# A change to a kernel

A Trainium2 kernel in Tile for eight cores. Each change is traced through the code before it is run; then its result is given, and at the end why.

## The inputs

From the reference program:

~~~python
D_MODEL = 1024
BATCH = 1
SEQ = 512
DEPTH = 2
CHUNK = 64
N_A_LAYERS = DEPTH // 2
N_B_LAYERS = DEPTH - N_A_LAYERS
POOL_WINDOWS = (2, 4, 8, 16)
N_POOL_GROUPS = len(POOL_WINDOWS)
POOL_GROUP_DIM = D_MODEL // N_POOL_GROUPS
HEAD_DIM = 64
N_HEADS = D_MODEL // HEAD_DIM
N_KV_HEADS = N_HEADS // 8
GROUP = N_HEADS // N_KV_HEADS
WINDOW = 128
WINDOW_CHUNKS = WINDOW // CHUNK
ROPE_THETA = 10000.0
N_EXPERTS = 32
TOP_K = 4
D_FF = D_MODEL // 4
EXPERT_BLOCK = 512
SWIGLU_LIMIT = 7.0
SWIGLU_ALPHA = 1.702
LN_EPS = 1e-5
DEEPNORM_ALPHA = (2.0 * DEPTH) ** 0.25
DEEPNORM_BETA = (8.0 * DEPTH) ** -0.25
kernel_name = "yoco_pool_swa_sink_moe_deepnorm_trunk"
_drawn_inputs = setup_float32
def setup_float32(seed: int = 0) -> dict:
    key = jax.random.key(0)
    ks = jax.random.split(key, 24)
    f32 = jnp.float32
    D = D_MODEL
    sd = D ** -0.5
    nrm = lambda k, shape, s: jax.random.normal(k, shape, f32) * s
    kv_dim = N_KV_HEADS * HEAD_DIM
    w_k = nrm(ks[10], (D, kv_dim), sd)
    w_v = nrm(ks[11], (D, kv_dim), sd * DEEPNORM_BETA)
    return {
        "x": nrm(ks[0], (BATCH, SEQ, D), 1.0),
        "c": nrm(ks[1], (BATCH, D), 1.0),
        "w_ada": nrm(ks[2], (DEPTH, D, 6 * D), sd),
        "b_ada": nrm(ks[3], (DEPTH, 6 * D), 0.01),
        "ln_g": 1.0 + nrm(ks[4], (DEPTH, 2, D), 0.05),
        "ln_b": nrm(ks[5], (DEPTH, 2, D), 0.01),
        "pool_w": nrm(ks[6], (N_A_LAYERS, N_POOL_GROUPS, POOL_GROUP_DIM, POOL_GROUP_DIM),
                       POOL_GROUP_DIM ** -0.5 * DEEPNORM_BETA),
        "pool_scale": 1.0 + nrm(ks[7], (N_A_LAYERS, D), 0.1),
        "w_kv_ada": nrm(ks[8], (D, 2 * D), sd),
        "b_kv_ada": nrm(ks[9], (2 * D,), 0.01),
        "w_kv": jnp.concatenate([w_k, w_v], axis=1),
        "w_q": nrm(ks[12], (N_B_LAYERS, D, N_HEADS * HEAD_DIM), sd),
        "w_o": nrm(ks[13], (N_B_LAYERS, N_HEADS * HEAD_DIM, D),
                    (N_HEADS * HEAD_DIM) ** -0.5 * DEEPNORM_BETA),
        "sinks": nrm(ks[14], (N_B_LAYERS, N_HEADS), 0.5),
        "w_router": nrm(ks[15], (DEPTH, D, N_EXPERTS), sd),
        "b_router": nrm(ks[16], (DEPTH, N_EXPERTS), 0.01),
        "w_up": nrm(ks[17], (DEPTH, N_EXPERTS, D, 2 * D_FF), sd),
        "b_up": nrm(ks[18], (DEPTH, N_EXPERTS, 2 * D_FF), 0.01),
        "w_down": nrm(ks[19], (DEPTH, N_EXPERTS, D_FF, D), D_FF ** -0.5 * DEEPNORM_BETA),
        "b_down": nrm(ks[20], (DEPTH, N_EXPERTS, D), 0.01),
    }
def setup_float32(seed=0):
    import zlib
    import numpy as np
    out = dict(_drawn_inputs(seed))
    spreads = {}
    factors = {'b_ada': 2.686,
     'b_kv_ada': 33.487,
     'sinks': 8.0,
     'b_router': 2.999,
     'b_up': 8.0,
     'b_down': 7.217}
    for name, (base, spread) in spreads.items():
        noise = np.random.default_rng([zlib.crc32(name.encode()), seed]).standard_normal(out[name].shape)
        drawn = base * np.exp(spread * noise) if base else spread * noise
        out[name] = __import__('jax').numpy.asarray(drawn.astype(out[name].dtype))
    for name, factor in factors.items():
        out[name] = (out[name] * factor).astype(out[name].dtype)
    return out
def setup_inputs():
    return {k: jnp.asarray(v).astype(jnp.bfloat16) for k, v in setup_float32(0).items()}
~~~

## The kernel

This version passes the check below. Parts that the changes do not touch are left out, as marked.

~~~python
from contextlib import ExitStack
import ml_dtypes
import numpy as np
import concourse.bass as bass
from concourse import mybir
BF = mybir.dt.bfloat16
F32 = mybir.dt.float32
U32 = mybir.dt.uint32
ALU = mybir.AluOpType
ACT = mybir.ActivationFunctionType
AX = mybir.AxisListType
G8 = [list(range(8))]
C8 = ("core_a", "core_b", "hbm")
ALPHA = 4.0 ** 0.25
EPS = 1e-5
WINS = (2, 4, 8, 16)
def input_shard_spec():
    return {
        "c": (None, C8),
        "w_ada": (None, C8, None),
        "w_kv_ada": (C8, None),
        "w_up": (None, C8, None, None),
        "b_up": (None, C8, None),
        "w_down": (None, C8, None, None),
    }
def _f32cols(a):
    return np.ascontiguousarray(a.astype(np.float32)).view(ml_dtypes.bfloat16)
def _static_pack():
    out = np.zeros((128, 1872), ml_dtypes.bfloat16)
    out[:, 0:128] = np.eye(128)
    for m in range(128):
        out[m + 32 if m % 64 < 32 else m - 32, 128 + m] = 1.0
    out[:, 256:320] = _f32cols(np.tile(np.arange(32, dtype=np.float32), (128, 1)))
    out[:, 320:576] = np.arange(256, 0, -1)
# ... lines 35 to 46 left out
def _core_pack():
    out = np.zeros((8, 128, 1024), ml_dtypes.bfloat16)
    band = np.zeros((2, 128, 4, 2, 64), np.float32)
    for v in range(2):
        for g, w in enumerate(WINS):
            for t in range(64):
                cnt = min(t + 1, w) if v == 0 else w
                base = t if v == 0 else 16 + t
                for j in range(cnt):
                    band[v, base - j, g, 0, t] += 1.0 / cnt
# ... lines 57 to 62 left out
    for r in range(8):
        out[r, :, 0:512] = band[min(r, 1)].reshape(128, 512)
        rope = np.zeros((128, 2, 64), np.float32)
        for m in range(128):
            sgn = -1.0 if m % 64 < 32 else 1.0
            rope[m, 0] = cos[r * 64:(r + 1) * 64, m % 32]
            rope[m, 1] = sgn * sin[r * 64:(r + 1) * 64, m % 32]
# ... lines 70 to 74 left out
def kernel(tc, ins, outs):
# ... lines 76 to 79 left out
    with ExitStack() as st:
        cp = st.enter_context(tc.tile_pool(name="const", bufs=1))
        wp = st.enter_context(tc.tile_pool(name="wts", bufs=1))
        sp = st.enter_context(tc.tile_pool(name="work", bufs=1))
        rp = st.enter_context(tc.tile_pool(name="rot", bufs=1))
        r2 = st.enter_context(tc.tile_pool(name="rot2", bufs=2))
        st.enter_context(tc.manual_schedule(engines={mybir.EngineType.SP, mybir.EngineType.Pool}))
        pp = st.enter_context(tc.tile_pool(name="psum", bufs=5, space=bass.MemoryType.PSUM))
        pa = st.enter_context(tc.tile_pool(name="pacc", bufs=1, space=bass.MemoryType.PSUM))
        def ps(shape=(128, 512), dt=F32):
            return pp.tile(list(shape), dt, tag="ps", name="ps")
        acc = [pa.tile([128, 512], F32, name=f"acc{i}") for i in range(3)]
        turn = [0]
        def region():
            turn[0] += 1
            return acc[turn[0] % 3][:]
        def allgather(dst, src, pat, then=None, **sizes):
            with tc.collective(replica_groups=G8, shared_outs=[dst], sems=1) as cc:
                inc = cc.remote_dma_broadcast_einops(dst, src, remote_sem=cc.sems[0], repeat=pat, sizes=sizes or None)
                if then:
                    then()
                cc.wait_inc(cc.sems[0], inc, acquire=[dst])
        def pair(ends, how, pat, **sizes):
            with tc.collective(replica_groups=G8, shared_outs=[d for d, _ in ends], sems=2) as cc:
                incs = [cc.remote_dma_broadcast_einops(d, s_, remote_sem=cc.sems[i], sizes=sizes or None, **{how: pat}) for i, (d, s_) in enumerate(ends)]
                for i, (d, _) in enumerate(ends):
                    cc.wait_inc(cc.sems[i], incs[i], acquire=[d])
        def alltoall(dst, src, pat, **sizes):
            with tc.collective(replica_groups=G8, shared_outs=[dst], sems=1) as cc:
                inc = cc.remote_dma_broadcast_einops(dst, src, remote_sem=cc.sems[0], rearrange=pat, sizes=sizes or None)
                cc.wait_inc(cc.sems[0], inc, acquire=[dst])
        def load(dst, src, eng=None):
            (eng or nc.sync).dma_start(out=dst, in_=src)
        def gate(ap):
            load(gt[0:1, 0:8], ap)
        gt = cp.tile([1, 8], F32, name="gt")
        warm = cp.tile([128, 1], F32, name="warm")
        nc.vector.memset(warm[:], 0.0)
        nc.scalar.activation(warm[:], warm[:], ACT.Tanh)
        c_sb = cp.tile([128, 1], BF, name="c_sb")
        load(c_sb[:], ins["c"].rearrange("o p -> p o"))
        wada0 = sp.tile([128, 5120], BF, tag="hT", name="wada", bufs=2)
        load(wada0[:, 0:2048], ins["w_ada"][0, :, 1024:3072])
        vr1 = cp.tile([112, 128], BF, name="vr1")
        load(vr1[0:96, :], ins["b_ada"].rearrange("l (j f) -> (l j) f", f=128), nc.scalar)
        load(vr1[96:112, :], ins["b_kv_ada"].rearrange("(j f) -> j f", f=128), nc.scalar)
        vr2 = cp.tile([72, 128], BF, name="vr2")
# ... lines 127 to 129 left out
        Wg = sp.tile([128, 4, 2, 256], BF, tag="P", name="Wg")
# ... lines 131 to 134 left out
        xpool = rp.tile([80, 1024], BF, tag="z", name="xpool")
        load(xpool[:], ins["x"][0, bass.ds(nc.s_assert_within(pid * 64 - 16 + is0 * 16, 0, 432), 80), :])
        kcf = cp.tile([128, 512], F32, name="kcf")
        kc = kcf[:].bitcast(BF)
        load(kcf[:], k_core[bass.ds(pid, 1), :, :].rearrange("o p f -> (o p) f"))
        kstf = cp.tile([128, 936], F32, name="kstf")
        kst = kstf[:].bitcast(BF)
        load(kstf[:], k_st[:, :], nc.scalar)
        sinkt = cp.tile([128, 4, 2], BF, name="sinkt")
# ... lines 144 to 146 left out
        wr = cp.tile([128, 2, 8, 32], BF, name="wr")
        brt = cp.tile([1, 2, 32], BF, name="brt")
        bupr = cp.tile([128, 2, 512], BF, name="bupr")
# ... lines 150 to 155 left out
        def load_up(l, es):
            for e in es:
                t = wp.tile([128, 8, 512], BF, tag="wup", name="wup", bufs=8)
                load(t[:], ins["w_up"][l, e].rearrange("(k p) f -> p k f", p=128))
                wup[l].append(t)
        def load_dn(l, es):
            for e in es:
                t = wp.tile([128, 2, 1024], BF, tag="wdn", name="wdn", bufs=4)
                load(t[:], ins["w_down"][l, e].rearrange("(k p) f -> p k f", p=128))
                wdn[l].append(t)
        bdn = cp.tile([32, 2, 1024], BF, name="bdn")
        wkv = wp.tile([128, 8, 256], BF, name="wkv")
        wkvs = wp.tile([128, 8, 128], BF, name="wkvs")
        wq, wo = [], []
        def loads1():
            load(bupr[0:4], ins["b_up"].rearrange("l e f -> e l f"))
            load_up(0, (0,))
        def load_qo(lst, nm, hf):
            w_ = wp.tile([128, 4, 1024], BF, tag="wup", name="wup", bufs=8)
            load(w_[:], ins[nm][0, hf * 512:(hf + 1) * 512, :].rearrange("(k p) n -> p k n", p=128))
            lst.append(w_)
        def loads2():
            load_up(0, (1, 2, 3))
            load_dn(0, range(4))
            load(wkv[:], ins["w_kv"].rearrange("(k p) n -> p k n", p=128))
            for hf in range(2):
                load_qo(wq, "w_q", hf)
                load_qo(wo, "w_o", hf)
        def loads3():
            load_up(1, (2, 3))
            load_dn(1, range(4))
# ... lines 187 to 190 left out
        prefix = kst[:, 832:1344].rearrange("p (a m) -> p a m", a=4)
        iota = kst[:, 1344:1856]
        slotno = kst[:, 1864:1870].bitcast(F32)
        ropet = kc[:, 512:768].bitcast(F32).rearrange("p (a t) -> p a t", a=2)
        masks = kc[:, 768:1024]
        ones = cp.tile([32, 128], BF, name="ones")
        nc.vector.memset(ones[:], 1.0)
        onesd = cp.tile([128, 128], F32, name="onesd")
        nc.vector.memset(onesd[:], 1.0 / 1024)
        onesr = cp.tile([1, 64], F32, name="onesr")
        nc.vector.memset(onesr[:], 1.0)
        onesb = cp.tile([128, 128], BF, name="onesb")
        nc.vector.memset(onesb[:], 1.0 / 1024)
        onesf = cp.tile([128, 128], F32, name="onesf")
        nc.vector.memset(onesf[:], 1.0)
        identf = cp.tile([128, 128], F32, name="identf")
        seven = cp.tile([128, 2], F32, name="seven")
        nc.vector.memset(seven[:, 0:1], 7.0)
        nc.vector.memset(seven[:, 1:2], 0.851 * 7.0)
        one16 = cp.tile([128, 16], F32, name="one16")
        nc.vector.memset(one16[:], 1.0)
        Wt = cp.tile([128, 20], BF, name="Wt")
        nc.vector.memset(Wt[:], 0.0)
        nhalf = cp.tile([64, 1], F32, name="nhalf")
        nc.vector.memset(nhalf[:], -0.5)
        bd = cp.tile([128, 2, 2, 128], BF, name="bd")
        nc.gpsimd.memset(bd[:], 0.0)
        vaug = cp.tile([128, 2, 65], BF, name="vaug")
# ... lines 219 to 221 left out
        cf = cp.tile([128, 4], F32, name="cf")
        nc.scalar.activation(cf[:, 0:1], c_sb[:], ACT.Tanh, scale=0.5)
        nc.vector.tensor_scalar(out=cf[:, 1:2], in0=cf[:, 0:1], scalar1=0.5, scalar2=0.5, op0=ALU.mult, op1=ALU.add)
        nc.vector.tensor_mul(cf[:, 2:3], cf[:, 1:2], c_sb[:])
        chl = cp.tile([128, 2], BF, name="chl")
        nc.vector.tensor_copy(chl[:, 0:1], cf[:, 2:3])
        nc.vector.tensor_sub(chl[:, 1:2], cf[:, 2:3], chl[:, 0:1])
        adac = cp.tile([128, 112], F32, name="adac")
        def ada_part(ws, nm, after=None):
# ... lines 231 to 237 left out
            src = cp.tile([128, n], F32, name="adas" + nm)
            with tc.issue_after(after.ins) if after else ExitStack():
                red = nc.vector.tensor_reduce(out=src[:], in_=p[:], op=ALU.add, axis=AX.X)
            allp = rp.tile([128, 8, n], F32, tag="zc" if nm == "C" else "adag" + nm, name="adag")
            return src, allp, red
        def ada(ws, nm, then=None):
            src, allp, _ = ada_part(ws, nm)
            allgather(allp[:], src[:], "R p f -> S p R f", then)
            return allp
        def ada_sum(allp, c0):
            n = allp.shape[2]
            nc.vector.tensor_reduce(out=adac[:, c0:c0 + n], in_=allp[:].rearrange("p r n -> p n r"), op=ALU.add, axis=AX.X)
            nc.vector.tensor_add(adac[:, c0:c0 + n], adac[:, c0:c0 + n], vcol[:, c0:c0 + n])
        def lng(l, i):
            return vcol[:, 112 + (l * 2 + i) * 8:112 + (l * 2 + i) * 8 + 8]
        def lnb(l, i):
            return vcol[:, 144 + (l * 2 + i) * 8:144 + (l * 2 + i) * 8 + 8]
        def bc(col):
            return col.unsqueeze(2).to_broadcast([128, 8, 64])
        def v3(t):
            return t.rearrange("p (k t) -> p k t", k=8)
        def col(nm):
            return cp.tile([128, 8], F32, name=nm)
        wada1 = [sp.tile([128, 3072], BF, tag="YT", name="wada1"), sp.tile([128, 3072], BF, tag="PT_", name="wada2"),
                 sp.tile([128, 2048], BF, tag="hT", name="wada3", bufs=2)]
        def rest_of_ada():
            load(wada0[:, 2048:5120], ins["w_ada"][0, :, 3072:6144], nc.gpsimd)
            load(wr[:], ins["w_router"].rearrange("l (k p) e -> p l k e", p=128), nc.gpsimd)
            load(brt[:], ins["b_router"][:, :].unsqueeze(0), nc.gpsimd)
            load(wada1[0][:], ins["w_ada"][1, :, 0:3072], nc.gpsimd)
        gA = ada([wada0[:, 0:2048]], "A", rest_of_ada)
        vcol = cp.tile([128, 184], F32, name="vcol")
# ... lines 270 to 284 left out
        pT = cp.tile([128, 8, 64], BF, name="pT")
        ax = rp.tile([128, 8, 64], F32, tag="base", name="base")
# ... lines 287 to 300 left out
        def warm_pe(n):
            t = ps()
            for _ in range(n):
                nc.tensor.matmul(t[:], lhsT=ident, rhs=kst[:, 0:512], start=True, stop=True)
        def residual(pm, gate_col, ax):
            z = rp.tile([128, 8, 64], F32, tag="z", name="z")
            p, pr = [ps((64, 1)), ps((64, 1))], ps((128, 64))
            for hf in range(2):
                hs = slice(hf * 4, hf * 4 + 4)
                nc.vector.tensor_mul(z[:, hs, :], pm[:, hs, :], gate_col[:, hs].unsqueeze(2).to_broadcast([128, 4, 64]))
                nc.vector.tensor_add(z[:, hs, :], z[:, hs, :], ax[:, hs, :])
                stats(z[:, hs, :], hf, p, pr)
            return z, p, pr
        def stats(zh, hf, p, pr):
            sq = r2.tile([128, 4, 64], F32, tag="sq", name="sq")
            nc.scalar.activation(sq[:], zh, ACT.Square)
            st = r2.tile([128, 2, 64], F32, tag="st", name="st")
            nc.vector.tensor_reduce(out=st[:, 0, :], in_=zh.rearrange("p k t -> p t k"), op=ALU.add, axis=AX.X)
            nc.vector.tensor_reduce(out=st[:, 1, :], in_=sq[:].rearrange("p k t -> p t k"), op=ALU.add, axis=AX.X)
            for c in range(2):
                nc.tensor.matmul(p[c][:], lhsT=st[:, c, :], rhs=onesd[:, 0:1], start=(hf == 0), stop=(hf == 1))
            nc.tensor.matmul(pr[:], lhsT=onesd[:], rhs=st[:, 0, :], start=(hf == 0), stop=(hf == 1))
        def rstd_of(z, p, pr):
            v = rp.tile([64, 4], F32, tag="vv", name="vv")
# ... lines 325 to 327 left out
            rs = rp.tile([64, 1], F32, tag="rstd", name="rstd")
            nc.gpsimd.tensor_tensor(out=rs[:], in0=v[:, 3:4], in1=nhalf[:], op=ALU.pow)
            zc = rp.tile([128, 8, 64], F32, tag="zc", name="zc")
            if isinstance(z, list):
                mean = rp.tile([128, 64], F32, tag="mean", name="mean")
                nc.scalar.copy(mean[:], pr[:])
            with tc.issue_after(var.ins):
                if isinstance(z, list):
                    for hf in range(2):
                        nc.vector.tensor_sub(zc[:, hf * 4:hf * 4 + 4, :], z[hf][:], mean[:].unsqueeze(1).to_broadcast([128, 4, 64]))
                else:
                    nc.vector.tensor_sub(zc[:], z[:], pr[:].unsqueeze(1).to_broadcast([128, 8, 64]))
            return zc, v, rs
        def normalized(zc, rs, after=None):
            dg = rp.tile([64, 64], F32, tag="dg", name="dg")
            nc.vector.tensor_scalar_mul(dg[:], ident[0:64, 0:64], rs[:])
            p3 = ps((128, 1, 64))
            nc.tensor.matmul(p3[:, 0, :], lhsT=onesf[0:64], rhs=dg[:], start=True, stop=True)
            xh = rp.tile([128, 8, 64], F32, tag="xh", name="xh")
            with tc.issue_after(after.ins) if after else ExitStack():
                nc.vector.tensor_mul(xh[:], zc[:], p3[:].to_broadcast([128, 8, 64]))
            return xh
        def layernorm(z, p, pr):
            zc, _, rs = rstd_of(z, p, pr)
            return normalized(zc, rs)
        def affine(dst, xh, A, B, split=0, rows=False):
            for k in range(8):
                o = dst[:, k % 4, k // 4, :] if rows else dst[:, k, :]
                if k < split:
                    nc.scalar.activation(o, xh[:, k, :], ACT.Identity, scale=A[:, k:k + 1], bias=B[:, k:k + 1])
                else:
                    nc.vector.tensor_scalar(out=o, in0=xh[:, k, :], scalar1=A[:, k:k + 1], scalar2=B[:, k:k + 1], op0=ALU.mult, op1=ALU.add)
        def AB(sh, sc, l, i, nm):
            A, B, s1 = col("A" + nm), col("B" + nm), col("S" + nm)
            nc.vector.tensor_scalar_add(s1[:], sc, 1.0)
            nc.vector.tensor_mul(A[:], s1[:], lng(l, i))
            nc.vector.tensor_mul(B[:], s1[:], lnb(l, i))
            nc.vector.tensor_add(B[:], B[:], sh)
            return A, B
        def resid(xh, l, i):
            base = rp.tile([128, 8, 64], F32, tag="base", name="base")
            ga, ba = gab[l, i]
            nc.gpsimd.tensor_mul(base[:], xh[:], bc(ga[:]))
            nc.gpsimd.tensor_add(base[:], base[:], bc(ba[:]))
            return base
        def router_weights(l, A, B):
            wra = rp.tile([128, 8, 32], F32, tag="wra", name="wra")
            nc.vector.tensor_mul(wra[:], wr32[:, l], A[:].unsqueeze(2).to_broadcast([128, 8, 32]))
            t = rp.tile([128, 2, 32], F32, tag="rt", name="rt")
            wrb = rp.tile([128, 8, 32], F32, tag="wrx", name="wrx")
# ... lines 378 to 380 left out
            p = ps((64, 2, 32))
            nc.tensor.matmul(p[:], lhsT=onesf[:, 0:64], rhs=t[:], start=True, stop=False)
            nc.tensor.matmul(p[:, 1, :], lhsT=onesr[:], rhs=br32[:, l, :], start=False, stop=True)
            sr = rp.tile([64, 2, 32], F32, tag="wrb", name="sr")
            nc.scalar.mul(sr[:, 1, :], p[:, 1, :], -1.0)
            nc.scalar.copy(sr[:, 0, :], p[:, 0, :])
            return wra, sr
        def router_sums(z, wra):
            p = ps((64, 32))
            for k in range(8):
                nc.tensor.matmul(p[:], lhsT=z[:, k, :], rhs=wra[:, k, :], start=(k == 0), stop=(k == 7))
            return p
        def route(p, sr, v, rs):
            lg = rp.tile([64, 32], F32, tag="lg", name="lg")
            nc.vector.scalar_tensor_tensor(out=lg[:], in0=sr[:, 0, :], scalar=v[:, 0:1], in1=p[:], op0=ALU.mult, op1=ALU.subtract)
            nc.vector.scalar_tensor_tensor(out=lg[:], in0=lg[:], scalar=rs[:], in1=sr[:, 1, :], op0=ALU.mult, op1=ALU.add)
            v8 = rp.tile([64, 8], F32, tag="v8", name="v8")
            i8 = rp.tile([64, 8], U32, tag="i8", name="i8")
            nc.vector.max(v8[:], lg[:])
            nc.vector.max_index(i8[:], v8[:], lg[:])
            nm = rp.tile([64, 1], F32, tag="nm", name="nm")
            nc.vector.tensor_scalar_mul(nm[:], v8[:, 0:1], -1.0)
            e4 = rp.tile([64, 4], F32, tag="e4", name="e4")
            sm = rp.tile([64, 2], F32, tag="sm", name="sm")
            nc.scalar.activation(e4[:], v8[:, 0:4], ACT.Exp, bias=nm[:], accum_out=sm[:, 0:1])
            i4 = rp.tile([64, 4], F32, tag="i4", name="i4")
            picked = nc.vector.tensor_copy(i4[:], i8[:, 0:4])
            oh = rp.tile([64, 4, 32], F32, tag="oh", name="oh")
            nc.vector.tensor_tensor(out=oh[:], in0=iota32.unsqueeze(1).to_broadcast([64, 4, 32]),
                                    in1=i4[:].unsqueeze(2).to_broadcast([64, 4, 32]), op=ALU.is_equal)
            nc.vector.reciprocal(sm[:, 1:2], sm[:, 0:1])
            nc.vector.tensor_mul(oh[:], oh[:], e4[:].unsqueeze(2).to_broadcast([64, 4, 32]))
            G = rp.tile([64, 32], F32, tag="G", name="G")
            nc.vector.tensor_reduce(out=G[:], in_=oh[:].rearrange("t k e -> t e k"), op=ALU.add, axis=AX.X)
            Gb = rp.tile([64, 32], BF, tag="Gb", name="Gb")
            return Gb, nc.vector.tensor_scalar_mul(Gb[:], G[:], sm[:, 1:2]), picked
        PE = mybir.EngineType.PE
        shapes = [bass.ShapeRegisterHandle(PE, i) for i in range(16)]
        def positions(Ga):
            m = rp.tile([128, 4, 4], BF, tag="m", name="m")
            nc.vector.tensor_scalar(out=m[:], in0=Ga[:].rearrange("p q e -> p e q"), scalar1=0.0, scalar2=None, op0=ALU.is_gt)
            pc = ps((128, 4))
            for q in range(4):
                nc.tensor.matmul(pc[:], lhsT=prefix[:, 2, :], rhs=m[:, :, q], start=(q == 0), stop=(q == 3))
            nc.vector.tensor_tensor_scan(out=Wt[:, 4:20], data0=one16[:], data1=m[:].rearrange("p e q -> p (e q)"), initial=0.0,
                                         op0=ALU.mult, op1=ALU.add)
            W = Wt[:].rearrange("p (e q) -> p e q", q=4)
            p = ps((128, 1, 4))
            for i in range(2):
                nc.tensor.matmul(p[:, 0, :], lhsT=prefix[:, i, :], rhs=W[:, 1 - i:5 - i, 3], start=(i == 0), stop=(i == 1))
            pg = pc[:].rearrange("p (g s) -> p g s", s=2)
            tot = rp.tile([128, 2, 2], F32, tag="tot", name="tot")
            nc.vector.tensor_reduce(out=tot[:, 0], in_=pg, op=ALU.add, axis=AX.X)
            nc.vector.tensor_reduce(out=tot[:, 1], in_=pg, op=ALU.max, axis=AX.X)
            cnt = rp.tile([128, 4], F32, tag="cnt", name="cnt")
            nc.vector.tensor_scalar_max(cnt[:], pc[:], 1.0)
            nc.vector.scalar_tensor_tensor(out=tot[:, 0], in0=tot[:, 1], scalar=127.0, in1=tot[:, 0], op0=ALU.add, op1=ALU.max)
            pos = rp.tile([128, 2, 4, 4], F32, tag="pos", name="pos")
            nc.vector.tensor_add(pos[:, 0], W[:, 1:5, :], p[:, 0, :].unsqueeze(2).to_broadcast([128, 4, 4]))
            fits = rp.tile([128, 2], F32, tag="fits", name="fits")
            nc.vector.tensor_scalar(out=fits[:], in0=tot[:, 0], scalar1=383.0, scalar2=64.0, op0=ALU.is_le, op1=ALU.mult)
            nc.vector.tensor_mul(pos[:, 0], pos[:, 0], m[:])
            n = rp.tile([128, 4], F32, tag="ct", name="n")
            nc.vector.scalar_tensor_tensor(out=n[:].rearrange("p (g s) -> p g s", s=2), in0=fits[:].unsqueeze(2).to_broadcast([128, 2, 2]), scalar=192.0,
                                           in1=cnt[:].rearrange("p (g s) -> p g s", s=2), op0=ALU.add, op1=ALU.min)
            nc.vector.tensor_scalar_add(pos[:, 1], pos[:, 0], -192.0)
            warm_pe(6)
            return pos, cnt, fits, n
        def dyn(ap, e):
            return (ap[:, 256:512] if e % 2 else ap[:, 0:256][:, ::-1]).shape_from_register(shapes[e])
        def expert_round(l, r, hrow, tg, pos, cnt, fits, n0, YT, G2):
            slot = rp.tile([128, 4, 4], F32, tag="slot", name="slot")
            posr, n = pos, n0
            if r:
                off = rp.tile([128, 2], F32, tag="off", name="off")
                nc.vector.tensor_scalar(out=off[:], in0=fits[:], scalar1=6.0, scalar2=192.0 * r, op0=ALU.mult, op1=ALU.add)
                posr = rp.tile([128, 2, 4, 4], F32, tag="posr", name="posr")
                n = rp.tile([128, 4], F32, tag="cr", name="n")
                for g in range(2):
                    gs = slice(2 * g, 2 * g + 2)
                    nc.vector.tensor_scalar(out=posr[:, 0, gs, :], in0=pos[:, 0, gs, :], scalar1=off[:, g:g + 1], scalar2=0.0, op0=ALU.subtract, op1=ALU.max)
                    nc.vector.tensor_scalar(out=n[:, gs], in0=cnt[:, gs], scalar1=off[:, g:g + 1], scalar2=1.0, op0=ALU.subtract, op1=ALU.max)
                nc.vector.tensor_scalar_min(n[:], n[:], 192.0)
                nc.vector.tensor_scalar_add(posr[:, 1], posr[:, 0], -192.0)
            ci = rp.tile([1, 4], mybir.dt.int32, tag="ci", name="ci")
            nc.vector.tensor_copy(ci[:], n[0:1, :])
            for g in range(2):
                gs = slice(2 * g, 2 * g + 2)
                nc.vector.scalar_tensor_tensor(out=slot[:, gs, :], in0=posr[:, 1, gs, :], scalar=0.0 if r else fits[:, g:g + 1], in1=posr[:, 0, gs, :],
                                               op0=ALU.is_le, op1=ALU.mult)
            top = rp.tile([1, 4, 2], F32, tag="top", name="top")
            wide = rp.tile([1, 2, 4], mybir.dt.int32, tag="wide", name="wide")
            def middles(g):
                _, v = nc.values_load_multi_w_load_instructions(wide[0:1, g, :], engines=[PE], min_val=1, max_val=512,
                                                                skip_runtime_bounds_check_because="column counts, each 1 or 512")
                nc.tensor.move_shape([shapes[8 + 2 * g], shapes[9 + 2 * g], shapes[12 + 2 * g], shapes[13 + 2 * g]], [[(1, v[i])] for i in range(4)])
            begin = []
            def extents():
                _, k = nc.values_load_multi_w_load_instructions(ci[0:1, :], engines=[PE], min_val=1, max_val=256,
                                                                skip_runtime_bounds_check_because="the counts are clamped to 1..256")
                for g in range(2):
                    k0, k1 = k[2 * g], k[2 * g + 1]
                    nc.tensor.move_shape([shapes[2 * g], shapes[2 * g + 1], shapes[2 * g + 4], shapes[2 * g + 5]], [[(-1, k0)], [(1, k1)], [(0, k0)], [(0, k1)]])
                    begin.append(256 - k0)
            P = sp.tile([128, 2, 4, 640], BF, tag="P", name="P")
            for e in range(4):
                hs = slice(256 * (e % 2), 256 * (e % 2) + 256)
                for q in range(4):
                    nc.vector.tensor_scalar(out=P[:, e // 2, q, hs], in0=ranks[:, hs], scalar1=slot[:, e, q:q + 1], scalar2=None, op0=ALU.is_equal)
            small = nc.vector if r else nc.gpsimd
            ng = n[0:1, :].rearrange("p (g s) -> p s g", s=2)
            small.tensor_add(top[:, 1, :], ng[:, 0], ng[:, 1])
            small.tensor_scalar(out=top[:, 0, :], in0=top[:, 1, :], scalar1=128.0, scalar2=511.0, op0=ALU.is_gt, op1=ALU.mult)
            small.tensor_scalar(out=top[:, 1, :], in0=top[:, 1, :], scalar1=256.0, scalar2=511.0, op0=ALU.is_gt, op1=ALU.mult)
            small.tensor_scalar(out=top[:, 2, :], in0=ng[:, 0], scalar1=128.0, scalar2=511.0, op0=ALU.is_lt, op1=ALU.mult)
            small.tensor_scalar(out=top[:, 3, :], in0=ng[:, 0], scalar1=128.0, scalar2=511.0, op0=ALU.is_gt, op1=ALU.mult)
            small.tensor_scalar_add(wide[:], top[:].rearrange("p c g -> p g c"), 1.0)
            ev = rp.tile([128, 2, 3], F32, tag="ev", name="ev")
            for g in range(2):
                small.tensor_scalar(out=ev[:, g, :], in0=slotno, scalar1=n[:, 2 * g:2 * g + 1], scalar2=None, op0=ALU.is_lt)
            small.memset(P[:, :, :, 512:640], 0.0)
            hT = [sp.tile([128, 8, 512], BF, tag="hT", name="hT", bufs=2) for g in range(2)]
            extents()
            for g in range(2):
                for dt in range(8):
                    pd = region()
                    for e in (2 * g, 2 * g + 1):
                        for q in range(4):
                            nc.tensor.matmul(dyn(pd, e), lhsT=hrow[:, dt // 4, q, (dt % 4) * 128:(dt % 4) * 128 + 128], rhs=dyn(P[:, g, q, 0:512], e),
                                             start=(q == 0), stop=(q == 3))
                    if dt % 2 and g:
                        nc.vector.tensor_copy(hT[g][:, dt, :], pd)
                    else:
                        nc.scalar.copy(hT[g][:, dt, :], pd)
                    if g and dt % 4 == 2:
                        middles(dt // 4)
            PT = sp.tile([128, 6, 512], BF, tag="PT_", name="PT_")
            ys = []
            bv = bupr[:, l, :].rearrange("e (j m g) -> e j m g", j=2, g=2)
            def up(g, j):
                pu = [region(), region()]
                for gi in range(2):
                    for e in (2 * g, 2 * g + 1):
                        wv = wup[l][e][:].rearrange("p k (j m g) -> p k j m g", j=2, g=2)
                        nc.tensor.matmul(dyn(pu[gi], e), lhsT=bv[:, j, :, gi], rhs=sel[:, e:e + 1].to_broadcast([128, 256]).shape_from_register(shapes[4 + e]),
                                         start=True, stop=False)
                        for k in range(8):
                            nc.tensor.matmul(dyn(pu[gi], e), lhsT=wv[:, k, j, :, gi], rhs=dyn(hT[g][:, k, :], e), start=False, stop=(k == 7))
                rl = r2.tile([128, 512], F32, tag="gq", name="rl")
                nc.scalar.activation(rl[:], pu[0], ACT.Relu, scale=-1.0, bias=seven[:, 0:1])
                th = r2.tile([128, 512], BF, tag="th", name="th")
                nc.scalar.activation(th[:], rl[:], ACT.Tanh, scale=-0.851, bias=seven[:, 1:2])
                li = r2.tile([128, 512], F32, tag="li", name="li")
                nc.vector.tensor_scalar(out=li[:], in0=pu[1], scalar1=8.0, scalar2=-6.0, op0=ALU.min, op1=ALU.max)
                nc.vector.scalar_tensor_tensor(out=li[:], in0=rl[:], scalar=7.0, in1=li[:], op0=ALU.subtract, op1=ALU.mult)
                return nc.vector.scalar_tensor_tensor(out=a[:, j, g, :].rearrange("p (s x) -> p s x", s=2)[:, :, 0:256], in0=th[:].rearrange("p (s x) -> p s x", s=2),
                                                      scalar=1.0, in1=li[:].rearrange("p (s x) -> p s x", s=2), op0=ALU.add, op1=ALU.mult)
            def scatter(g):
                p = ps((128, 3, 4))
                for c in range(3):
                    for q in range(4):
                        nc.tensor.matmul(p[:, c, :], lhsT=P[:, g, q, bass.ds(begin[g] + c * 128, 128)], rhs=tg[:, g, q, :], start=(q == 0), stop=(q == 3))
                w4 = r2.tile([128, 3, 4], F32, tag="w4", name="w4")
                nc.vector.tensor_copy(w4[:], p[:])
                tk = r2.tile([128, 2, 3], F32, tag="tk", name="tk")
                nc.vector.tensor_add(tk[:, 0], w4[:, :, 0], w4[:, :, 1])
                nc.vector.tensor_sub(tk[:, 1], w4[:, :, 2], w4[:, :, 3])
                nc.vector.tensor_mul(tk[:, 1], tk[:, 1], ev[:, g, :])
                nc.vector.tensor_add(tk[:, 1], tk[:, 1], w4[:, :, 3])
                for c in range(3):
                    nc.vector.tensor_scalar(out=PT[:, g * 3 + c, :], in0=iota, scalar1=tk[:, 0, c:c + 1], scalar2=tk[:, 1, c:c + 1], op0=ALU.is_equal, op1=ALU.mult)
            def down(g):
                if not ys:
                    ys.append(sp.tile([128, 6, 1024], BF, tag="P", name="y"))
                for c in range(3):
                    for hf in range(2):
                        py = region()
                        odd = (1, shapes[12 + 2 * g] if c == 0 else shapes[7 + 2 * g + c])
                        parts = (((0, None), odd), (odd, (0, shapes[13 + 2 * g])), (odd,))[c]
                        for i, (s_, wd) in enumerate(parts):
                            for j in range(2):
                                o, w_ = py, wdn[l][2 * g + s_][:, j, hf * 512:hf * 512 + 512]
                                if wd:
                                    o, w_ = o.shape_from_register(wd), w_.shape_from_register(wd)
                                nc.tensor.matmul(o, lhsT=a[:, j, g, bass.ds(begin[g] + (256 * s_ + 128 * c), 128)], rhs=w_, start=(i == 0 and j == 0),
                                                 stop=(i == len(parts) - 1 and j == 1))
                        if hf:
                            nc.vector.tensor_copy(ys[0][:, 3 * g + c, 512:1024], py)
                        else:
                            nc.scalar.copy(ys[0][:, 3 * g + c, 0:512], py)
            def combine(po, dt, g):
                for c in ((1, 2, 0) if g else (0, 1, 2)):
                    o, w_ = po[:], PT[:, 3 * g + c]
                    if c:
                        o, w_ = o.shape_from_register(shapes[7 + 2 * g + c]), w_.shape_from_register(shapes[7 + 2 * g + c])
                    nc.tensor.matmul(o, lhsT=ys[0][:, 3 * g + c, dt * 128:(dt + 1) * 128], rhs=w_, start=(g == 0 and c == 0), stop=(g == 1 and c == 0))
            mid = up(0, 0)
            scatter(0)
            up(0, 1)
            scatter(1)
            up(1, 0)
            down(0)
            up(1, 1)
            early, late = [], None
            for dt in range(4):
                early.append(ps())
                combine(early[dt], dt, 0)
            down(1)
            for dt in range(8):
                if dt < 4:
                    po = early[dt]
                else:
                    po = ps()
                    combine(po, dt, 0)
                combine(po, dt, 1)
                if not YT:
                    YT.append(sp.tile([128, 2, 8, 4, 64], BF, tag="YT", name="YT"))
                dst = YT[0][:, dt // 4, :, dt % 4, :].rearrange("p r (q x) -> p q r x", q=4)
                src = po[:].rearrange("p (q r x) -> p q r x", q=4, r=8)
                gc = G2[:, dt:dt + 1]
                if r:
                    more = rp.tile([128, 512], F32, tag="zc", name="more")
                    nc.vector.tensor_scalar_mul(more[:], po[:], gc)
                    nc.vector.tensor_add(dst, dst, more[:].rearrange("p (q r x) -> p q r x", q=4, r=8))
                elif dt % 2 == 0:
                    nc.scalar.mul(dst, src, gc)
                else:
                    cp_ = nc.vector.tensor_scalar_mul(dst, src, gc)
                    late = cp_ if dt == 1 else late
            return mid, late
        gC = []
        a = cp.tile([128, 2, 2, 1024], BF, name="a")
        nc.gpsimd.memset(a[:, :, :, 256:512], 0.0)
        nc.gpsimd.memset(a[:, :, :, 768:1024], 0.0)
        tg = cp.tile([128, 2, 4, 4], BF, name="tg")
        for g in range(2):
            nc.gpsimd.tensor_copy(tg[:, g, :, 0:2], kst[:, 1856:1864].rearrange("p (q a) -> p q a", a=2))
        def moe_layer(l, zc, v, rs, xh, A2, B2, G2, rsum, sr):
            hb = rp.tile([128, 4, 2, 64], BF, tag="hb", name="hb")
            Gb, gb_done, picked = route(rsum, sr, v, rs)
            xh = normalized(zc, rs, picked) if xh is None else xh
            warm_pe(4 if l else 2)
            for k in range(8):
                o = hb[:, k % 4, k // 4, :]
                if k % 4 == 0 or k == 5:
                    nc.scalar.activation(o, xh[:, k, :], ACT.Identity, scale=A2[:, k:k + 1], bias=B2[:, k:k + 1])
                else:
                    (nc.vector if k % 2 else nc.gpsimd).tensor_scalar(out=o, in0=xh[:, k, :], scalar1=A2[:, k:k + 1], scalar2=B2[:, k:k + 1], op0=ALU.mult, op1=ALU.add)
            pt = ps((128, 4, 128), BF)
            for j in range(4):
                nc.tensor.transpose(pt[:, j, :], hb[:, j], ident)
            hr = rp.tile([128, 512], BF, tag="orow", name="orow")
            nc.scalar.copy(hr[:], pt[:].rearrange("p j d -> p (j d)"))
            hrow = sp.tile([128, 2, 4, 512], BF, tag="hrow", name="hrow")
            Ga = rp.tile([128, 4, 4], BF, tag="Ga", name="Ga")
            ends = [(Ga[:], Gb[:], "rearrange", "R (q p) (S e) -> S (R p) q e", {"q": 4, "e": 4})]
            ends += [(hrow[:, b], hr[b * 64:(b + 1) * 64, :], "repeat", "R (q p) f -> S (R p) q f", {"q": 4}) for b in range(2)]
            if l == 0:
                src, allp, _ = ada_part([w[:] for w in wada1], "C", gb_done)
                ends.append((allp[:], src[:], "repeat", "R p f -> S p R f", None))
                gC.append(allp)
            pg = ps((32, 64), BF)
            nc.tensor.transpose(pg[:], Gb[:], ident[0:64, 0:64])
            GT = rp.tile([32, 64], BF, tag="GT", name="GT")
            nc.scalar.copy(GT[:], pg[:])
            pb = ps((128, 8, 64))
            for dt in range(8):
                nc.tensor.matmul(pb[:, dt, :], lhsT=bdn[:, l, dt * 128:(dt + 1) * 128], rhs=GT[:], start=(dt == 0), stop=(dt == 7))
            with tc.collective(replica_groups=G8, shared_outs=[e[0] for e in ends], sems=len(ends)) as cc:
                incs = [cc.remote_dma_broadcast_einops(d, s_, remote_sem=cc.sems[i], sizes=sizes, **{how: pat}) for i, (d, s_, how, pat, sizes) in enumerate(ends)]
                for i, e in enumerate(ends):
                    cc.wait_inc(cc.sems[i], incs[i], acquire=[e[0]])
            if l == 0:
                gate(Ga[0:1, 0:4, :].rearrange("p q e -> p (q e)").bitcast(F32))
                loads1()
                loads2()
            pos, cnt, fits, n0 = positions(Ga)
            nc.scalar.mul(tg[:, :, :, 2:4], Ga[:].rearrange("p q (g s) -> p g q s", g=2), -0.5)
            base = resid(xh, l, 0)
            ri = rp.tile([1, 1], mybir.dt.int32, tag="ri", name="ri")
            YT = []
            mid, late = expert_round(l, 0, hrow, tg, pos, cnt, fits, n0, YT, G2)
            with tc.issue_after(mid.ins):
                nc.vector.tensor_tensor(out=ri[:], in0=fits[0:1, 0:1], in1=fits[0:1, 1:2], op=ALU.min)
            add = rp.tile([128, 8, 64], F32, tag="z", name="add")
            with tc.issue_after(late.ins):
                nc.vector.tensor_mul(add[:], pb[:], bc(G2))
                nc.vector.tensor_add(add[:], add[:], base[:])
            many = nc.values_load(ri[0:1, 0:1], engines=[PE, mybir.EngineType.DVE, mybir.EngineType.Activation], min_val=0, max_val=64)
            with tc.If(many < 32):
                for r in (1, 2):
                    expert_round(l, r, hrow, tg, pos, cnt, fits, n0, YT, G2)
            got2 = sp.tile([128, 2, 8, 4, 64], BF, tag="P", name="got")
            got = [got2[:, hf] for hf in range(2)]
            pf = []
            for hf in range(2):
                t = ps((128, 4, 64))
                nc.tensor.matmul(t[:], lhsT=identf[:], rhs=add[:, hf * 4:hf * 4 + 4, :], start=True, stop=False)
                pf.append(t)
            warm_pe(6)
            pair([(g, YT[0][:, hf]) for hf, g in enumerate(got)], "rearrange", "R p S k t -> S p R k t")
            if l == 0:
                gate(got2[0:1, 1, 0, 0, 0:16].bitcast(F32))
                load_up(1, (0, 1))
            for hf in range(2):
                for r in range(8):
                    nc.tensor.matmul(pf[hf][:], lhsT=ident, rhs=got2[:, hf, r], start=False, stop=(r == 7))
            p, pr = [ps((64, 1)), ps((64, 1))], ps((128, 64))
            for hf in range(2):
                stats(pf[hf][:], hf, p, pr)
            return pf, p, pr
        partB = ada_part([wada0[:, 2048:5120]], "B")
        zpp = residual(pm, g1s, ax)
        sel = cp.tile([128, 4], BF, name="sel")
        nsink = rp.tile([128, 8], F32, tag="nsink", name="nsink")
        nc.gpsimd.tensor_copy(identf[:], ident)
        with tc.issue_after(partB[2].ins):
            nc.vector.tensor_copy(sel[:], ident[:, 0:4])
            nc.vector.memset(sel[64:65, :], 1.0)
            nc.vector.tensor_scalar_mul(nsink[:], sinkt[:].rearrange("p j u -> p (j u)"), -1.0)
        xhs = []
        gB = partB[1]
        allgather(gB[:], partB[0][:], "R p f -> S p R f", lambda: xhs.extend(rstd_of(*zpp)))
        gate(gB[0:1, 0, 0:8])
        load(wada1[1][:], ins["w_ada"][1, :, 3072:6144])
        load(wada1[2][:], ins["w_kv_ada"][:, :])
        load(bdn[:], ins["b_down"].rearrange("l e d -> e l d"))
        wr32 = cp.tile([128, 2, 8, 32], F32, name="wr32")
        nc.scalar.mul(wr32[:], wr[:], -1.0)
        br32 = cp.tile([1, 2, 32], F32, name="br32")
        nc.scalar.mul(br32[:], brt[:], -1.0)
        ada_sum(gB, 24)
        A2, B2 = AB(adac[:, 24:32], adac[:, 32:40], 0, 0, "2a")
        xh = normalized(xhs[0], xhs[2])
        wra, sr = router_weights(0, A2, B2)
        zpp = moe_layer(0, *xhs, xh, A2, B2, adac[:, 40:48], router_sums(zpp[0], wra), sr)
        ada_sum(gC[0], 48)
        A1, B1 = AB(adac[:, 48:56], adac[:, 56:64], 0, 1, "1b")
        Ak, Bk = AB(adac[:, 96:104], adac[:, 104:112], 0, 1, "kv")
        A2, B2 = AB(adac[:, 72:80], adac[:, 80:88], 1, 0, "2b")
        nc.gpsimd.tensor_copy(wkvs[:, :, 0:64], wkv[:, :, 64:128])
        nc.gpsimd.tensor_copy(wkvs[:, :, 64:128], wkv[:, :, 0:64])
        xh = layernorm(*zpp)
        hkv = rp.tile([128, 8, 64], BF, tag="hb", name="hb")
        affine(hkv, xh, Ak, Bk, 3)
        h1 = rp.tile([128, 8, 64], BF, tag="h1", name="h1")
        affine(h1, xh, A1, B1, 3)
        base = resid(xh, 0, 1)
        pk = ps((128, 2, 64))
        for s in range(2):
            for k in range(8):
                w = wkv[:, k, 0:128] if s == 0 else wkvs[:, k, :]
                nc.tensor.matmul(pk[:, s, :], lhsT=w, rhs=hkv[:, k, :], start=(k == 0), stop=(k == 7))
        pv = ps((128, 128))
        for s in range(2):
            for k in range(8):
                nc.tensor.matmul(pv[s * 64:(s + 1) * 64, :], lhsT=hkv[:, k, :], rhs=wkv[:, k, 128:256], start=(k == 0), stop=(k == 7))
        msg = rp.tile([128, 256], BF, tag="msg", name="msg")
        kb = rp.tile([128, 2, 64], BF, tag="kb", name="kb")
        nc.vector.tensor_copy(kb[:], pk[:])
        nc.scalar.copy(msg[:, 128:256], pv[:])
        prk = ps((128, 2, 64))
        nc.tensor.matmul(prk[:], lhsT=perm, rhs=kb[:], start=True, stop=True)
        cosb = ropet[:, 0, :].unsqueeze(1)
        sinb = ropet[:, 1, :].unsqueeze(1)
        kt1 = rp.tile([128, 2, 64], F32, tag="kt1", name="kt1")
        kt2 = rp.tile([128, 2, 64], F32, tag="kt2", name="kt2")
        nc.vector.tensor_mul(kt1[:], pk[:], cosb.to_broadcast([128, 2, 64]))
        nc.vector.tensor_mul(kt2[:], prk[:], sinb.to_broadcast([128, 2, 64]))
        nc.vector.tensor_add(msg[:, 0:128].rearrange("p (s t) -> p s t", s=2), kt1[:], kt2[:])
        kvall = sp.tile([128, 8, 256], BF, tag="hT", name="hT", bufs=2)
        def own_keys():
            for kvh in range(2):
                for par in range(2):
                    s = kvh ^ par
                    rr = slice(par * 64, par * 64 + 64)
                    nc.gpsimd.tensor_copy(bd[rr, kvh, par, 64:128], msg[rr, s * 64:(s + 1) * 64])
            nc.gpsimd.tensor_copy(vaug[64:128, :, 0:64], msg[64:128, 128:256].rearrange("p (a d) -> p a d", a=2))
        allgather(kvall[:], msg[:], "R p f -> S p R f", own_keys)
        prev = nc.scalar.snap((vpid + 7) % 8)
        kp = rp.tile([128, 256], BF, tag="kp", name="kp")
# ... lines 762 to 775 left out
        qb = rp.tile([128, 8, 64], BF, tag="qb", name="qb")
# ... lines 777 to 779 left out
        qt1 = rp.tile([128, 8, 64], F32, tag="zc", name="qt1")
        qt2 = rp.tile([128, 8, 64], F32, tag="z", name="qt2")
        nc.vector.tensor_mul(qt1[:], qb[:], cosb.to_broadcast([128, 8, 64]))
        nc.vector.tensor_mul(qt2[:], prq[:], sinb.to_broadcast([128, 8, 64]))
        qT = rp.tile([128, 8, 64], BF, tag="qT", name="qT")
        nc.vector.tensor_add(qT[:], qt1[:], qt2[:])
        mx = rp.tile([128, 8], F32, tag="mx", name="mx")
        sk = rp.tile([128, 8], F32, tag="sk", name="sk")
        P_ = rp.tile([128, 8, 128], BF, tag="z", name="P_")
        O = rp.tile([128, 8, 64], BF, tag="qb", name="O")
# ... lines 790 to 799 left out
        for b2 in range(2):
# ... lines 801 to 803 left out
            nmx = r2.tile([128, 4], F32, tag="nmx", name="nmx")
            nc.vector.scalar_tensor_tensor(out=nmx[:], in0=mx[:, bs], scalar=-1.0, in1=nsink[:, bs], op0=ALU.mult, op1=ALU.min)
            for u in range(4):
                nc.scalar.activation(P_[:, b2 * 4 + u, :], pj[:, u, :], ACT.Exp, bias=nmx[:, u:u + 1])
# ... lines 808 to 810 left out
        for b2 in range(2):
# ... lines 812 to 814 left out
            PT = r2.tile([128, 4, 128], BF, tag="th", name="PT")
            nc.vector.tensor_copy(PT[:], ppt[:])
            PTs.append(PT)
        for b2 in range(2):
            bs = slice(b2 * 4, b2 * 4 + 4)
# ... lines 820 to 822 left out
            rs = r2.tile([128, 4], F32, tag="rs", name="rs")
# ... lines 824 to 829 left out
        oT = rp.tile([128, 8, 64], BF, tag="h1", name="oT")
# ... lines 831 to 840 left out
        o16 = rp.tile([128, 4, 2, 64], BF, tag="hb", name="hb")
        for k in range(8):
# ... lines 843 to 845 left out
            nc.vector.tensor_scalar(out=o16[:, k % 4, k // 4, :], in0=xh[:, k, :], scalar1=lng(1, 1)[:, k:k + 1], scalar2=lnb(1, 1)[:, k:k + 1],
                                    op0=ALU.mult, op1=ALU.add)
        pt = ps((128, 4, 128), BF)
        for j in range(4):
            nc.tensor.transpose(pt[:, j, :], o16[:, j], ident)
        orow = rp.tile([128, 512], BF, tag="orow", name="orow")
        nc.vector.tensor_copy(orow[:], pt[:].rearrange("p j d -> p (j d)"))
        ov = out[0].rearrange("(p q) (b f) -> b p q f", q=4, b=2)
        fin = sp.tile([128, 2, 4, 512], BF, tag="P", name="fin")
        pair([(fin[:, b], orow[b * 64:(b + 1) * 64, :]) for b in range(2)], "repeat", "R (p q) f -> S (R p) q f", q=4)
        for b in range(2):
            (nc.sync if b else nc.scalar).dma_start(out=ov[b], in_=fin[:, b])
~~~

## The check

Each version is built for the chip and then run in the instruction-level simulator with its race detector on. The run must end, and the outputs must be finite and agree with the reference within bounds. A version can fail by a data race, a semaphore race, a deadlock, NaN or inf, wrong values, a read of memory that it has not written, or a refusal by the build. The simulator fills memory that was never written with NaN and refuses most reads of bytes that still belong to an earlier tile. Tile gives a tile its slot at its first write; tiles of one tag take their slots in the order in which the code first writes them, while other ready work may be reordered; a deadlock over slots is found when the kernel is built.

## Change 1, to the kernel above

~~~diff
--- before.py
+++ after.py
@@ -548,13 +548,13 @@
                 nc.vector.tensor_mul(tk[:, 1], tk[:, 1], ev[:, g, :])
                 nc.vector.tensor_add(tk[:, 1], tk[:, 1], w4[:, :, 3])
                 for c in range(3):
-                    nc.vector.tensor_scalar(out=PT[:, g * 3 + c, :], in0=iota, scalar1=tk[:, 0, c:c + 1], scalar2=tk[:, 1, c:c + 1], op0=ALU.is_equal, op1=ALU.mult)
+                    small.tensor_scalar(out=PT[:, g * 3 + c, :], in0=iota, scalar1=tk[:, 0, c:c + 1], scalar2=tk[:, 1, c:c + 1], op0=ALU.is_equal, op1=ALU.mult)
             def down(g):
                 if not ys:
                     ys.append(sp.tile([128, 6, 1024], BF, tag="P", name="y"))
-                for c in range(3):
+                for c in (2, 1, 0):
                     for hf in range(2):
-                        py = region()
+                        py = region() if c else ps()[:]
                         odd = (1, shapes[12 + 2 * g] if c == 0 else shapes[7 + 2 * g + c])
                         parts = (((0, None), odd), (odd, (0, shapes[13 + 2 * g])), (odd,))[c]
                         for i, (s_, wd) in enumerate(parts):
@@ -579,15 +579,15 @@
             up(0, 1)
             scatter(1)
             up(1, 0)
+            up(1, 1)
             down(0)
-            up(1, 1)
             early, late = [], None
-            for dt in range(4):
+            for dt in range(2):
                 early.append(ps())
                 combine(early[dt], dt, 0)
             down(1)
             for dt in range(8):
-                if dt < 4:
+                if dt < 2:
                     po = early[dt]
                 else:
                     po = ps()
~~~

### Trace

1. The diff by hunk.
 - `scatter`: the three `PT` builds move from `nc.vector` to `small`; this touches `iota`, `tk` (r2, two slots) and `PT` (tag `PT_`).
 - `down`: `c` runs 2, 1, 0, and for `c == 0` `py` is a `ps` tile instead of an `acc` bank.
 - The calls: `up(1, 1)` goes ahead of `down(0)`.
 - The combine loops: `early` shrinks from 4 to 2 tiles, with the matching `dt < 2`.

2. Does `small` exist and suit the engine? `small = nc.vector if r else nc.gpsimd` runs in the body before `scatter(0)` is called. In round 0, GpSimd reads `iota` and `tk` and writes `PT`; all three are in SBUF, whereas the PSUM source `p` is still read by the vector copy into `w4`. The Trainium skill's PSUM page bars GpSimd only from PSUM. Two `[128, 1]` F32 pointer scalars share a dtype, and `hb` already uses this instruction form with bf16 output. `is_equal` followed by `mult` keeps its operands. Legal.

3. Rounds 1 and 2 sit in `tc.If(many < 32)`, whose value is loaded for PE, DVE and Activation only. A Pool instruction there would have no condition. With `r` = 1 or 2, `small` is `nc.vector`, so none appears.

4. Pool is scheduled in code order; can it block? Before the new instructions it has `resid`'s two operations, the `top`/`wide`/`ev` work and the `P` memset, all earlier in code. `PT`'s first write needs the previous `PT_` owner gone: `wada1[1]` in layer 0, read by `ada_part` "C" before the gather, or the former `PT` in layer 1. Then it needs `tk`, made by DVE from PE's scatter matmuls. Those need `P` with its Pool memset, already ahead. `add` needs `base`, also ahead of the new instructions. No producer lies behind its consumer on Pool. The `tk` slots: `scatter(0)` and `scatter(1)` take two; a later round's first write waits for the Pool readers. Tile orders Pool's `PT` write before `combine`'s matmuls.

5. Is the `ps` tile in `down` fully written before `ps()[:]` is copied whole? For `c == 0`, `parts` is `((0, None), odd)`. Part 0 has no shape register, so its `start` matmul writes 512 columns. The second adds 1 or 512 columns through `shapes[12 + 2 * g]`. Every column read was written.

6. For `c` = 1 and 2 the first part uses `shapes[8 + 2g]` or `shapes[9 + 2g]`, width 1 or 512. At width 1 the copy reads 511 columns left in the `acc` bank. Could these be unwritten under the new rotation? The 16 `hT` trips already pass through all three banks and copy each whole, although `dyn` writes only `k0` and `k1` columns. Thus each bank is fully written before `down` in any version that got that far. The initial fill is among lines left out, but `down` introduces no earlier first read. The leftovers are finite, and the corresponding slots are empty: `P` gives zero weights there, so `tk[:, 1]` and `PT` are zero. `combine` also narrows to the same width. Values hold.

7. Does the order of `c` matter? Each `c` writes its own `ys[0][:, 3 * g + c]` and reads its own `a` columns. The last is at most `255 + 512 + 128`, inside 1024. `middles` has set the registers during `hT`. `ys` takes tag `P` at its first copy, after `scatter(1)`, `P`'s last reader, has been issued. No cycle.

8. Does early `up(1, 1)` overwrite anything? It writes `a[:, 1, 1]`; `down(0)` reads `a[:, :, 0]`. Its two `acc` banks rotate with dependencies tracked, and `rl`, `th`, `li` alternate over two slots.

9. PSUM slots, five for `ps`. `pb` stays until `add`, which follows `late` at `dt == 1`. After the scatter tiles: `pb`, two from `down(0)`, `early[0]`, `early[1]` make five. `down(1)`'s first `ps` waits for the ACT copy of `down(0)` `hf` 0, its second for the DVE copy; both depend on earlier work. At `dt = 2` the tile takes a slot freed by a `down(1)` copy or by an evacuation. For `dt` 2 to 7, `combine(po, dt, 0)` opens with a full-width `start` and `combine(po, dt, 1)` follows. `late` is still set at `dt == 1`. No wait needs `pb` released first in round 0 up to `late`; even four rotating slots advance there.

10. Two accumulation groups in a bank? `ps` and `acc` tiles occupy separate banks, and the two early groups have a tile each, so no other group's `start` clears their bits while they are open.

11. No place fails. The riskiest new access is the whole-bank copy from a fresh `ps` tile in `down`, closed by `((0, None), odd)`, which writes all 512 columns; next is slot pressure from `pb`, closed by step 9. The forecast is a pass.

Verdict before the run: it passes the check (chance of passing: 88 in 100).

### Result

The version passed the check.

## Why change 1 passed

A near version deadlocked:

~~~text
concourse.bass_interp.DeadlockException: Deadlock detected!
Tile ps_1134 (needed by I-1135, InstMatmult from kernel.py::565) is waiting for a slot of tag 'ps' (without tag= or offset=, a tile's tag is its name) of pool 'psum' (bufs=5); all of that tag's slots are held by ps_1102, ps_1106, ps_1110, ps_1114, ps_544.
If the tiles on a line above must be live at the same time, raise bufs= for their tag or give some of them another tag.
Core 0, ins I-1136, InstMatmult from kernel.py::565 deadlocked waiting for instruction I-1135, InstMatmult from kernel.py::565 to start in instruction I-1136
[cut]
~~~

From that version to this one:

~~~diff
--- before.py
+++ after.py
@@ -583,10 +583,10 @@
             down(0)
             early, late = [], None
-            for dt in range(4):
+            for dt in range(2):
                 early.append(ps())
                 combine(early[dt], dt, 0)
             down(1)
             for dt in range(8):
-                if dt < 4:
+                if dt < 2:
                     po = early[dt]
                 else:
~~~

The place most likely to break is the five-slot `ps` tag while `down(1)` runs. Tile gives a slot at first write and frees it only after the last access. `pb` is filled before `expert_round` and read last in `add`, which `tc.issue_after(late.ins)` puts behind the `dt == 1` evacuation. Each `early` tile stays open until `combine(po, dt, 1)`, whose `ys` comes from `down(1)`.

With `for dt in range(2)`, `pb` and two `early` tiles hold three slots, leaving two for `py = region() if c else ps()[:]` at `c == 0`. These need only the matmuls of `down(1)` and their copies, so the round advances; later `combine` tiles take slots that copies free.

In the near version `range(4)` made four `early` tiles. Its message lists five holders: `ps_1102`, `ps_1106`, `ps_1110`, `ps_1114` and `ps_544`; likely the four `early` tiles and `pb`. `ps_1134`, likely the `c == 0` tile of `down(1)`, waits for a slot. The four wait for `down(1)`, and `pb` for an evacuation behind it: a cycle. The rule is the slot rule given with the check, and the message shows it applied.

On a chip. No chip run of this version is shown, and a pass in the simulator leaves that open.

The trace in hindsight. The forecast was right. Step 9 decided it: it counted `pb`, two `early` tiles and `down`'s tiles against five slots and found that "No wait needs `pb` released first", which the pass bears out. Step 11 ranks slot pressure second; the near version's run shows that it was the place that breaks. Step 6 rests on lines left out for the first fill of the `acc` banks, and its "Thus each bank is fully written" infers a write from earlier whole-bank copies; the pass settles only that no unwritten read was met. Recounted, step 7's bound is 255 + 512 + 128 = 895, inside 1024.

To carry over. When a change gives a PSUM tag a new user between tiles that stay open, count the tag's live tiles at that point, with long-held ones such as `pb`, and check that a free slot remains for the work that closes them.
